# A change to a kernel

A Trainium2 kernel in raw Bass. Each change is traced through the code before it is run; then its result is given, and at the end why.

## The inputs

From the reference program:

~~~python
D_MODEL = 1024
BATCH = 1
SEQ = 1024
DEPTH = 2
CHUNK = 64
CONV_W = 4
EPS = 1e-6
F32 = jnp.float32
GDN_HEADS = 4
GDN_DK = 128
GDN_DV = 128
GDN_W = GDN_HEADS * GDN_DV
SSD_HEADS = 16
SSD_P = 64
SSD_N = 128
SSD_GROUPS = 2
SSD_W = SSD_HEADS * SSD_P
RET_HEADS = 4
RET_DK = 128
RET_DV = 128
RET_W = RET_HEADS * RET_DV
ROPE_BASE = 10000.0
MIX_W = GDN_W + SSD_W + RET_W
GDN_SIZES = [GDN_HEADS * GDN_DK, GDN_HEADS * GDN_DK, GDN_W, GDN_W, GDN_HEADS, GDN_HEADS]
SSD_SIZES = [SSD_W, SSD_GROUPS * SSD_N, SSD_GROUPS * SSD_N, SSD_W, SSD_HEADS]
RET_SIZES = [RET_HEADS * RET_DK, RET_HEADS * RET_DK, RET_W, RET_W]
IN_SIZES = GDN_SIZES + SSD_SIZES + RET_SIZES
N_IN = sum(IN_SIZES)
GDN_CONV_CH = 2 * GDN_HEADS * GDN_DK + GDN_W
SSD_CONV_CH = SSD_W + 2 * SSD_GROUPS * SSD_N
kernel_name = "hybrid_gdn_ssd_retention_parallel_groups"
_drawn_inputs = setup_inputs
def setup_inputs(seed: int = 0) -> dict:
    key = jax.random.key(seed)
    ks = jax.random.split(key, 16)
    nrm = jax.random.normal
    def inv_softplus_dt(k, shape):
        dt = jnp.exp(jax.random.uniform(k, shape, F32, np.log(1e-3), np.log(1e-1)))
        return dt + jnp.log(-jnp.expm1(-dt))
    return {
        "x": nrm(ks[0], (BATCH, SEQ, D_MODEL), F32),
        "pre_norm": 1.0 + 0.05 * nrm(ks[1], (DEPTH, D_MODEL), F32),
        "post_norm": 1.0 + 0.05 * nrm(ks[2], (DEPTH, D_MODEL), F32),
        "w_in": nrm(ks[3], (DEPTH, D_MODEL, N_IN), F32) * D_MODEL ** -0.5,
        "gdn_conv": nrm(ks[4], (DEPTH, CONV_W, GDN_CONV_CH), F32) * CONV_W ** -0.5,
        "gdn_A_log": jnp.log(jax.random.uniform(ks[5], (DEPTH, GDN_HEADS), F32, 1.0, 16.0)),
        "gdn_dt_bias": inv_softplus_dt(ks[6], (DEPTH, GDN_HEADS)),
        "gdn_norm": 1.0 + 0.05 * nrm(ks[7], (DEPTH, GDN_DV), F32),
        "ssd_conv": nrm(ks[8], (DEPTH, CONV_W, SSD_CONV_CH), F32) * CONV_W ** -0.5,
        "ssd_conv_b": 0.02 * nrm(ks[9], (DEPTH, SSD_CONV_CH), F32),
        "ssd_A_log": jnp.log(jax.random.uniform(ks[10], (DEPTH, SSD_HEADS), F32, 1.0, 16.0)),
        "ssd_dt_bias": inv_softplus_dt(ks[11], (DEPTH, SSD_HEADS)),
        "ssd_D": 1.0 + 0.1 * nrm(ks[12], (DEPTH, SSD_HEADS), F32),
        "ssd_norm": 1.0 + 0.05 * nrm(ks[13], (DEPTH, SSD_W), F32),
        "ret_norm": 1.0 + 0.05 * nrm(ks[14], (DEPTH, RET_DV), F32),
        "w_out": nrm(ks[15], (DEPTH, MIX_W, D_MODEL), F32) * MIX_W ** -0.5,
    }
def setup_inputs(seed=0):
    import zlib
    import numpy as np
    out = dict(_drawn_inputs(seed))
    spreads = {}
    factors = {'gdn_norm': 2.947, 'ret_norm': 3.054, 'ssd_conv_b': 3.076}
    for name, (base, spread) in spreads.items():
        noise = np.random.default_rng([zlib.crc32(name.encode()), seed]).standard_normal(out[name].shape)
        drawn = base * np.exp(spread * noise) if base else spread * noise
        out[name] = __import__('jax').numpy.asarray(drawn.astype(out[name].dtype))
    for name, factor in factors.items():
        out[name] = (out[name] * factor).astype(out[name].dtype)
    return out
~~~

## The kernel

This version passes the check below. Parts that the changes do not touch are left out, as marked.

~~~python
from contextlib import ExitStack
import numpy as np
import concourse.bass as bass
from concourse import mybir
ALU = mybir.AluOpType
ACT = mybir.ActivationFunctionType
F32 = mybir.dt.float32
F32R = mybir.dt.float32r
P = 128
D, SEQ, DEPTH = 1024, 1024, 2
HALF = 512
NT = HALF // P
KD = D // P
PARTS = DEPTH * SEQ // HALF
EPS = 1e-6
GH, SH, RH = 4, 16, 4
SG, SP = 2, 64
HG = SH // SG
DK = 128
NDEC = GH + SH
NSM = GH + NDEC
LEVELS = 7
# ... lines 23 to 29 stand in the diff
N_GDN_PC, N_GZ, N_BC, N_SZ, N_SX, N_RET = 6, 2, 2, 2, 2, 8
PIECES = ([("gz", 0)] + [("gdn", i) for i in range(3)] + [("bc", i) for i in range(N_BC)] + [("gz", 1)]
          + [("gdn", i) for i in range(3, N_GDN_PC)]
          + [(k, g, i) for g in range(SG) for k, n in (("sx", N_SX), ("sz", N_SZ)) for i in range(n)]
          + [("ret", i) for i in range(N_RET)])
AT = {piece: i for i, piece in enumerate(PIECES)}
def m_of(piece, half):
    return {"gdn": 0, "bc": 12}.get(piece[0], 16 + 4 * piece[1]) + 2 * piece[-1] + half
NTH = {m: n for n, m in enumerate(m_of(piece, half) for piece in PIECES if piece[0] in ("gdn", "bc", "sx") for half in range(2))}
# ... lines 39 to 41 left out
UNITS = D // PC
SLOTS = 2
# ... lines 44 to 50 left out
C_BLK = C_LEV + (LEVELS - FIRST) * 128
# ... lines 52 to 60 left out
def constants():
# ... lines 62 to 82 left out
    half = DK // 2
    inv = (np.float32(10000.0) ** (-np.arange(half, dtype=np.float32) / half)).astype(np.float32)
    ang = (np.arange(SEQ, dtype=np.float32)[:, None] * inv[None, :]).astype(np.float32).astype(np.float64)
    ang = ang.reshape(SEQ // P, P, half).transpose(1, 0, 2)
    rope = np.zeros((SEQ // HALF, P, ROPE), np.float32)
    for i in range(SEQ // HALF):
        a = ang[:, i * NT:(i + 1) * NT]
# ... lines 90 to 110 stand in the diff
        out += [("bc_turn", p, g), ("x_turn", p, g), ("ssd_l", p, g, 0)]
        for c in range(NT):
            out += [("ssd_l", p, g, c + 1)] * (c + 1 < NT) + [("ssd_y", p, g, c)]
    for h in range(RH):
        out += [("ret_turn", p, h), ("ret_s", p, h)] + [("ret_o", p, h, c) for c in range(NT)]
    return out
def side_steps(step):
    k, p = step[:2]
    if k in ("gdn_o", "ret_o") and step[3] == NT - 1:
# ... lines 120 to 169 left out
                        add(("cum_turn", p))
                if (i, half) == (0, 1):
                    add(("small", p))
    return out
# ... lines 174 to 179 stand in the diff
    def run(engine, work, *after, shared=False):
        begin = max([clock[engine], clock["port"] if shared else 0] + [at.get(e, 0) for e in after])
        clock[engine] = begin + work
        if shared:
            clock["port"] = begin + work - 100
        return clock[engine] + 60
    def act(work, *after, table=None):
# ... lines 187 to 189 left out
        return run("act", work, *after)
    def dma(work, *after):
        return run("dma", work, *after) + 1700
    def load_piece(n, after=()):
        for half in range(2):
            at["w_in", n, half] = dma(MB if n // len(PIECES) % 2 else MB // 2, *after)
    def needs(step):
# ... lines 197 to 214 left out
        if k == "out":
            return [("mixT", p, r[0], 2 * r[2] + 1), ("unit", out_no(step))]
        if k == "split_out":
            return [("raw", out_no(step)), ("kept", out_no(step) - 2)]
# ... lines 219 to 225 stand in the diff
            return [("base", p, r[0], r[1] - 1)]
        if k == "gdn_p":
            return [("x", p, *r)]
        if k == "gdn_xx":
            return [("pp", p, *r), ("xt", p, *r)]
        if k == "gdn_s":
            return [("state", p, r[0], r[1] - 1), ("kq", p, r[0])] if r[1] else [("kq", p, r[0])]
        if k == "gdn_v":
            return [("resid", p, *r), ("xt", p, r[0], LEVELS, r[1] // 2), ("vb", p, r[0])]
        if k == "gdn_o":
            return [("vhat", p, *r), ("kdc", p, r[0])]
        if k == "gdn_fin1":
            return [("gdn_oo", p, r[0]), ("gate", p, AT["gz", r[0] // 2])]
# ... lines 239 to 277 left out
    def play(step):
        k, p = step[:2]
        r = step[2:]
        after = needs(step)
        pe = lambda w: run("pe", w, *after, "banks")
        dve = lambda w, *e: run("dve", w, *e)
        both = lambda w, *e: run("dve", w, *e, shared=True)
        pool = lambda w, *e: run("pool", w, *e, shared=True)
        def mark(name, time):
            at[name] = time
# ... lines 288 to 357 left out
        elif k == "out":
            mark("n", pe(UNIT))
            if r[2] == NT // 2 - 1:
# ... lines 361 to 364 left out
                if r[:2] == (GROUPS - 1, UNITS - 1):
                    at["xf", p, 0] = clock["pe"] + 5500 if p < PARTS - 1 else 0
            mark(("acc", p, r[2]) if r[0] == GROUPS - 1 and r[1] == UNITS - 1 else "n", dve(640, "n"))
        elif k == "gdn_decay":
            mark("n", dve(1040, *after))
            mark(("et", p, r[0]), act(600, "n", table="exp"))
        elif k == "gdn_turn":
# ... lines 372 to 376 left out
            mark(("kdc", p, r[0]), dve(640))
        elif k == "gdn_gram":
            mark("n", pe(4 * LINE))
# ... lines 380 to 399 stand in the diff
        elif k == "gdn_p":
            h, lv, j = r
            if FIRST < lv < LEVELS - 1:
                mark(("xt", *step[1:]), dve(370, *after))
            mark("n", pe(2 * LINE))
            mark(("pp", *step[1:]), dve(380, "n"))
            if lv == LEVELS - 1:
                after = []
                mark("n", pe(2 * TURN))
                mark(("xt", *step[1:]), act(340, "n"))
        elif k == "gdn_xx":
            h, lv, j = r
            mark("n", pe(2 * LINE))
            mark(("x", p, h, lv + 1, j) if lv < LEVELS - 1 else ("xt", p, h, LEVELS, j), dve(380, "n"))
# ... lines 414 to 432 left out
        elif k in ("gdn_fin2", "ret_fin2"):
# ... lines 434 to 518 left out
    done, smalls = {("small", -1)}, -1
    sides = {k: [] for k in ("ssd", "fin", "norm", "post", "scale", "split", "unit")}
# ... lines 521 to 525 left out
    turns = [s for p in range(PARTS) for g in range(GROUPS)
# ... lines 527 to 536 left out
    def emit(step):
        plan.append(step)
        at["banks"] = bank_due(step)
        play(step)
        done.add(step)
        for pool, tag in bank_uses(step):
            if pool == "mix":
                held.append(tag)
                if (step[0], tag[-1]) != ("gdn_open", "v"):
                    at["emptied", tag] = clock["act" if emptied_by_act(step, tag) else "dve"] + 60
        if step[0] == "gdn_x0":
            at["emptied", ("gdn_open", *step[1:], "v")] = clock["dve"] + 60
        if step[0] == "split_small":
            nonlocal smalls
            smalls = step[1]
            order.append(("small", step[1]))
        if step[0] == "split_out" or step[0] == "out" and step[1] % 2 and step[4] == 0 and out_no(step) < TAIL:
            order.append(("out", *step[1:4]))
        for chain, s in side_steps(step):
            sides[chain].append(s)
        if step[0] == "out" and step[4] == NT // 2 - 1:
            p, u = divmod(out_no(step) + 2, GROUPS * UNITS)
            if p % 2 == 0 and p < PARTS:
                sides["unit"].append(("split_out", p, *divmod(u, UNITS)))
        if step[0] == "mix_turn":
            if step[1:3] == (PARTS - 1, GROUPS - 1):
                outs.extend(("out", *step[1:3], u, tp) for tp in range(NT // 2) for u in range(UNITS))
            elif step[2] or step[3] == GH - 1:
                outs.extend(("out", *step[1:3], u, tp) for u in range(UNITS) for tp in range(NT // 2))
    def known(step):
        k, p = step[:2]
# ... lines 568 to 582 stand in the diff
                "ssd_l": lambda: ("gdn_fin1", p, GH - 1),
                "ssd_y": lambda: ("ssd_mask", p, *r),
                "mix_turn": lambda: (("gdn_fin3", p, r[-1]), ("ssd_norm3", p, 0), ("ssd_norm3", p, 1), ("ret_fin3", p, RH - 1))[r[0]],
                "ret_turn": lambda: ("proj", p, AT["ret", 2 * r[0] + 1], 1, Q - 1),
                "ret_o": lambda: ("ret_fin3", p, r[0] - 1) if r[0] and not r[1] else None}.get(k)
        need = need and need()
        if k == "final" and p < PARTS - 1:
            need = ("out", p, GROUPS - 1, UNITS - 1, NT // 2 - 1)
        if k == "ssd_y" and ("proj", p, AT["sz", r[0], N_SZ - 1], 1, Q - 1) not in done:
            return False
        if k == "split_out" and not (ring_free() and out_no(step) == sum(u[0] == "out" for u in order)):
            return False
        if k == "x_turn" and r[0] == 0 and ("gdn_fin1", p, GH - 1) not in done:
            return False
        if k == "ret_turn" and r[0] == 0 and ("ssd_norm3", p, SG - 1) not in done:
            return False
# ... lines 599 to 606 stand in the diff
        if side and due(side) <= now:
            next(q for q in sides.values() if q and q[0] == side).pop(0)
            emit(side)
            continue
        if turns and known(turns[0]) and due(turns[0]) <= now + NEAR and not outs:
            emit(turns.pop(0))
            continue
        step = mix[mix_at] if mix_at < len(mix) and known(mix[mix_at]) else None
        if step and due(step) <= now + NEAR:
# ... lines 616 to 623 stand in the diff
        front_needs = [n for n in front[front_at][1] if n not in done] if front_at < len(front) else [None]
        if front_at < len(front) and front[front_at][0][0] == "split_small" and not ring_free():
            front_needs.append(("ring", ))
        wait = due(step) - now if step else OUT_WAIT + 1
        late = not front_needs and due(front[front_at][0]) > now + LATE
        stuck = any(n and n[0] not in ("split", "rescale") for n in front_needs) or front_at == len(front)
        unit = outs[0] if outs and ("small", smalls) in done and (outs[0][2] or not outs[0][1] or ("final", outs[0][1] - 1, NT - 1) in done) and (outs[0][1] % 2 or ("split_out", *outs[0][1:4]) in done) else None
        if unit and unit[1:3] == (PARTS - 1, GROUPS - 2):
            if front_at < len(front) and not stuck and len(outs) <= KEEP or front_at == len(front) and step and wait < HOLD:
                unit = None
        if unit and due(unit) <= now + NEAR and (late or stuck or wait > OUT_WAIT and apart >= APART):
            emit(outs.pop(0))
            apart = 0
        elif not front_needs and (not late or not (step or unit)):
            apart += front[front_at][0][0] == "proj"
            emit(front[front_at][0])
            front_at += 1
        elif front_needs and front_needs[0] and front_needs[0][0] in ("split", "rescale"):
# ... lines 642 to 648 stand in the diff
    return plan
def emptied_by_act(step, tag):
    k = step[0]
    return (k in ("small", "small2", "cum_turn", "x_turn") or k == "gdn_p" and tag != step
            or (k, tag[-1]) in (("gdn_turn", "q"), ("gdn_s", "q"), ("bc_turn", 0), ("ret_turn", "k")))
def half_after(p, i, half):
    return ("proj", p, i + half, 1 - half, Q - 1)
# ... lines 656 to 668 stand in the diff
def out_no(step):
    return (step[1] * GROUPS + step[2]) * UNITS + step[3]
def unit_split_no(u):
    return u - GROUPS * UNITS * ((u // (GROUPS * UNITS) + 1) // 2)
def split_no(n):
    return n - len(PIECES) * ((n // len(PIECES) + 1) // 2)
def loads_done(n):
    return sum(32 if m // len(PIECES) % 2 else 16 for m in range(n % W_RING, n + 1, W_RING))
def kept_done(n):
    return sum(32 for m in range(n % W_RING, n + 1, W_RING) if m // len(PIECES) % 2 == 0)
def slot_of(p, i, half):
    kind = PIECES[i][0]
    if kind == "gdn":
# ... lines 682 to 687 left out
def slot_reader(n):
    p, j = divmod(n, 10)
    if j < 4:
        return ("gdn_open", p, j)
# ... lines 692 to 697 left out
def frees(p, i, half):
    need = []
    n = slot_of(p, i, half)
    if n is not None and n >= SLOTS:
        need.append(slot_reader(n - SLOTS))
    g = gate_of(p, i)
    if g is not None and g >= 2:
        need.append(("mix_turn", p, 0, 2 * PIECES[i][2] + 1) if g % 4 == 2 else ("mix_turn", (g - 2) // 4, (g - 2) % 4))
    if PIECES[i][0] == "bc" and p:
        need.append(("ssd_y", p - 1, SG - 1, NT - 1))
    return need
def no_state(step):
    return step[1] % 2 == 0 and step[3] == 0
def bank_uses(step):
    k = step[0]
    if k == "norm":
        return [("mix", (*step, j)) for j in range(2)]
    if k in ("small", "small_turn", "small2", "cum_turn", "gdn_xx", "gdn_v"):
        return [("mix", step)]
    if k == "gdn_p":
        return [("mix", step)] + [("mix", (*step, "t"))] * (step[3] == LEVELS - 1)
# ... lines 719 to 747 left out
def hybrid_kernel(nc, x, w_in, w_small, w_out, cons, rope, pars, rows, post_norm, out):
# ... lines 749 to 761 left out
    with ExitStack() as ctx:
# ... lines 763 to 767 left out
        at = -(-(SBUF - nc.sbuf_bytes_remaining) // 32) * 32
# ... lines 769 to 786 left out
        slot = sb("slot", SLOTS, 4 * HALF)
# ... lines 788 to 807 left out
        xrs, ssr, frs, sss = sb("xrs", 2), sb("ssr", NT), sb("frs", NT), sb("sss", 2 * NT)
        wk = sb("wk", 12, NT, P)
        et = sb("et", GH, NT, P)
# ... lines 811 to 821 stand in the diff
        bt = flat[:, 0:512].rearrange("p (c n) -> p c n", c=NT)
        gT = flat[:, 512:1024].rearrange("p (c n) -> p c n", c=NT)
        xt = flat[:, 1024:3072].rearrange("p (c n) -> p c n", c=NT)
# ... lines 825 to 851 left out
        pars_in, rows_in, later = sem("pars_loaded"), sem("rows_loaded"), sem("later_consts_loaded")
# ... lines 853 to 865 left out
        S = {n: sem(n) for n in names}
# ... lines 867 to 874 left out
        def bank4(tag, n=NT):
            return bank(tag).rearrange("p (c n) -> p c n", c=n)
        def wait_filled(eng, tag):
            eng.wait_ge(filled[bank_of[tag]], use_of[tag] + 1)
        def wait_emptied(eng, tag):
            eng.wait_ge(emptied[bank_of[tag]], use_of[tag] + 1)
        def empty(ins, tag):
            ins.then_inc(emptied[bank_of[tag]], 1)
# ... lines 883 to 980 left out
        def _(sp):
            for _, n, key in loads:
                kind, p = key[:2]
                if kind == "later":
                    sp.dma_start(con[:, C_LEV:], cons[:, C_LEV:]).then_inc(later, 16)
                    for l in range(1, DEPTH):
                        sp.dma_start(par[:, l, :], pars[l]).then_inc(later, 16)
                elif kind == "x":
                    if n >= NT:
                        wait_filled(sp, ("norm", (n - 2) // NT, (n - 2) % NT, 1))
                    if p and key[2] < 2:
                        wait_filled(sp, ("ssd_y", p - 1, SG - 1, NT - 1, "w"))
# ... lines 993 to 1018 left out
                elif kind == "et_rows":
                    sp.wait_ge(cum_stored, 16 * (p + 1))
                    if p:
                        wait_filled(sp, ("ssd_y", p - 1, SG - 1, NT - 1, "w"))
                        sp.wait_ge(S["ssd_ygated"], NT * SG * p)
# ... lines 1024 to 1040 left out
                elif kind == "in":
# ... lines 1042 to 1044 left out
                    for j in range(2):
                        cols = slice(j * KD * PC // 2, (j + 1) * KD * PC // 2)
                        if p % 2 == 0:
                            sp.dma_start(wr[:, n % W_RING, cols], w_in[p // 2, key[2]][:, cols]).then_inc(w_in_sem[n % W_RING][j], 16)
                        else:
                            sp.dma_start(w_hi[:, n % W_RING, cols].bitcast(F32), w_split[key[2], 0][:, cols]).then_inc(w_in_sem[n % W_RING][j], 16)
                            sp.dma_start(w_lo[:, n % W_RING, cols].bitcast(F32), w_split[key[2], 1][:, cols]).then_inc(w_in_sem[n % W_RING][j], 16)
# ... lines 1052 to 1069 left out
                elif kind == "tail":
                    for v in range(W_RING):
                        wait_filled(sp, ("proj", PARTS - 1, len(PIECES) - 1 - v, 1))
# ... lines 1073 to 1088 left out
            for t in range(NT):
                sp.wait_ge(x_stored[t], 16 * PARTS)
# ... lines 1091 to 1093 left out
        def wsm_parts(p):
            r, n = unit_no["small", p] % 2, KD * NSM
            both = wo_parts[:, r, n:3 * n].rearrange("p (k e n) -> p k e n", k=KD, e=2)
            return wo[:, r, 0:n].rearrange("p (k n) -> p k n", k=KD), both
        @block.tensor
        def _(pe):
            last_use = {}
            def opened(tag):
                if use_of[tag]:
                    pe.wait_ge(emptied[bank_of[tag]], use_of[tag])
                return bank(tag)
            def close(ins, tag):
                ins.then_inc(filled[bank_of[tag]], 1)
            def mm(o, a, b, start=True, stop=True):
                return nc.tensor.matmul(o, a, b, start=start, stop=stop)
            def turn(o, a):
                return nc.tensor.transpose(o, a, ident)
            pe.wait_ge(loaded, 16)
            for s in plan:
# ... lines 1113 to 1122 left out
                elif k == "small":
                    b = opened(s)
                    both = wsm_parts(p)[1]
# ... lines 1126 to 1210 left out
                elif k == "gdn_turn":
                    h = s[2]
                    n = 10 * p + h
                    pe.wait_ge(S["silu_done"], 24 * p + NTH[3 * h + 1] + 1)
# ... lines 1215 to 1229 left out
                elif k == "gdn_open":
                    h = s[2]
                    own = slot[:, (10 * p + h) % SLOTS, :]
                    pe.wait_ge(S["silu_done"], 24 * p + NTH[3 * h + 2] + 1)
# ... lines 1234 to 1243 left out
                elif k == "gdn_p":
                    h, lv, j = s[2:]
                    if lv == FIRST:
                        pe.wait_ge(S["gdn_xt"], GH * p + h + 1)
                    else:
                        wait_emptied(pe, ("gdn_xx", p, h, lv - 1, j))
# ... lines 1250 to 1252 left out
                    close(i, s)
                    if lv == LEVELS - 1:
                        tag = (*s, "t")
                        b = opened(tag)
                        for c in range(2):
                            i = turn(b[:, c * P:(c + 1) * P], X[:, 2 * j + c, :])
                        close(i, tag)
                elif k == "gdn_xx":
                    h, lv, j = s[2:]
                    wait_emptied(pe, ("gdn_p", *s[1:]))
                    if lv == LEVELS - 1:
                        wait_emptied(pe, ("gdn_p", *s[1:], "t"))
                    elif lv > FIRST:
# ... lines 1266 to 1272 stand in the diff
                    h, c = s[2:]
                    if c:
                        wait_emptied(pe, ("gdn_o", p, h, c - 1))
                    pe.wait_ge(S["gdn_kq"], GH * p + h + 1)
                    for name, src in (("k", kr), ("q", qr)):
                        tag = (*s, name)
                        close(mm(opened(tag)[:, 0:P], src[:, c, :], st_g[:, h, :]), tag)
                elif k == "gdn_v":
                    h, c = s[2:]
                    wait_emptied(pe, ("gdn_xx", p, h, LEVELS - 1, c // 2))
                    if no_state(s):
# ... lines 1284 to 1290 stand in the diff
                    if c == 0:
                        opened(oo)
                        wait_emptied(pe, ("gdn_open", p, h, "a"))
                        wait_emptied(pe, ("gdn_turn", p, h, "k"))
                    wait_emptied(pe, ("gdn_v", p, h, c))
                    b = opened(s)[:, 0:P]
                    close(mm(b, kdc[h % 2][:, c, :], vhat[:, c % 2, :]), s)
                    i = mm(bank(oo)[:, c * P:(c + 1) * P], att[:, c, :], vhat[:, c % 2, :])
                    if c == NT - 1:
                        close(i, oo)
# ... lines 1301 to 1307 left out
                elif k == "mix_turn":
# ... lines 1309 to 1311 left out
                    else:
                        pe.wait_ge(S["ssd_mixed"], SG * p + s[2])
# ... lines 1314 to 1319 left out
                elif k == "bc_turn":
                    pe.wait_ge(S["silu_done"], 24 * p + NTH[15] + 1)
# ... lines 1322 to 1332 left out
                elif k == "x_turn":
                    g = s[2]
                    n = 10 * p + 4 + g
                    pe.wait_ge(S["silu_done"], 24 * p + NTH[19 + 4 * g] + 1)
# ... lines 1337 to 1383 left out
                elif k == "ret_o":
# ... lines 1385 to 1388 left out
                    if c == 0:
                        opened(oo)
                        wait_emptied(pe, ("ret_s", p, h))
                        wait_emptied(pe, ("proj", p, AT["ret", 2 * h + 1], 1))
# ... lines 1393 to 1405 left out
        def _(dve):
            n_step = [0]
            def chain(ins):
                n_step[0] += 1
                ins.then_inc(dve_step, 1)
                dve.wait_ge(dve_step, n_step[0])
            tt, ts, stt = nc.vector.tensor_tensor, nc.vector.tensor_scalar, nc.vector.scalar_tensor_tensor
            blocks = lambda a: a.rearrange("p c (b n) -> p c b n", n=BASE)
            own_block = con[:, C_BLK:C_BLK + NBLK].unsqueeze(1).unsqueeze(3).broadcast_to([P, NT, NBLK, BASE])
# ... lines 1415 to 1427 left out
            for s in plan:
                k, p = s[0], s[1]
                l, first_half = p // 2, p % 2 == 0
                if k == "norm":
                    t = s[2]
                    for j in range(2):
                        tag = (*s, j)
                        wait_filled(dve, tag)
                        cols = slice(t * P, (t + 1) * P)
# ... lines 1437 to 1471 left out
                elif k == "proj":
                    i, half, q = s[2], s[3], s[4]
                    tag = s[:4]
                    if conv_at is not None:
# ... lines 1476 to 1484 left out
                        if j >= 1 and not odd:
                            stt(o, r[:, j:j + HALF], w[:, j:j + 1], o, ALU.mult, ALU.add).then_inc(S["conv_done"], 1)
# ... lines 1487 to 1529 left out
                elif k == "gdn_turn":
# ... lines 1531 to 1551 left out
                    empty(tt(kdc[h % 2], bank4(tag), over_cols(dec[:, 1, :, h]), ALU.mult), tag)
                elif k == "gdn_gram":
# ... lines 1554 to 1556 left out
                    if n == 0:
                        dve.wait_ge(later, 16 * DEPTH)
                    dve.wait_ge(S["gdn_exp"], n + 1)
                    wait_filled(dve, s)
                    for c in range(NT):
                        ins = stt(aT[:, c, :], bank4(s)[:, c, :], own[:, 0, c:c + 1], et[:, h, c, :], ALU.mult, ALU.mult)
# ... lines 1563 to 1590 stand in the diff
                    own = sc[:, n % 2]
                    dve.wait_ge(S["gdn_rstd"], n + 1)
                    tag = ("gdn_open", p, h, "v")
                    wait_filled(dve, tag)
                    empty(tt(vb, bank4(tag), over_cols(rs[:, 0:4]), ALU.mult), tag)
                    chain(ts(own[:, 2, :], rs[:, 4:8], DK ** -0.5, None, ALU.mult))
                    chain(tt(own[:, 3, :], own[:, 2, :], own[:, 2, :], ALU.mult))
# ... lines 1598 to 1603 stand in the diff
                            dve.wait_ge(S["gdn_xt"], GH * p + h + 1)
                        empty(tt(X[:, own], X[:, own], bank4(s)[:, 0:2], ALU.subtract), s)
                    else:
                        wait_emptied(dve, ("gdn_p", *s[1:], "t"))
# ... lines 1608 to 1625 stand in the diff
                        wait_filled(dve, tag)
                        empty(stt(resid[:, c % 2, :], bank(tag)[:, 0:P], dec[:, 0, c, h:h + 1], vb[:, c, :],
                                  ALU.mult, ALU.subtract), tag)
                elif k == "gdn_v":
                    h, c = s[2:]
                    wait_filled(dve, s)
                    empty(ts(vhat[:, c % 2, :], bank(s)[:, 0:P], sc[:, (GH * p + h) % 2, 0 if no_state(s) else 1, c:c + 1], None,
                             ALU.mult), s)
                elif k == "gdn_o":
# ... lines 1635 to 1638 left out
                    else:
                        if c:
                            wait_emptied(dve, ("gdn_o", p, h, c - 1))
                        empty(stt(st_g[:, h, :], st_g[:, h, :], dec[:, 2, c, h:h + 1], bank(s)[:, 0:P],
                                  ALU.mult, ALU.add), s)
                elif k == "gdn_fin1":
# ... lines 1645 to 1647 left out
                    wait_emptied(dve, ("gdn_s", p, h, NT - 1, "q"))
                    empty(tt(oq, oq, bank4(oo), ALU.add), oo)
                    wait_emptied(dve, oo)
                    wait_emptied(dve, ("proj", p, AT["gz", h // 2], 1))
                    g = gate[:, 4 * p % 2, :, h * P:(h + 1) * P]
                    tt(g, g, oq, ALU.mult).then_inc(S["o_gated"], 1)
                elif k == "gdn_fin2":
# ... lines 1655 to 1657 left out
                    dve.wait_ge(S["o_squares"], n + 1)
# ... lines 1659 to 1662 left out
                elif k == "gdn_fin3":
# ... lines 1664 to 1668 left out
                    dve.wait_ge(S["o_gated"], GH * p + h + 1)
                    tt(g, g, over_cols(ss[:, 6:10]), ALU.mult).then_inc(S["o_mixed"], 1)
                elif k == "ret_fin2":
                    n = 8 * p + 4 + s[2]
                    dve.wait_ge(S["o_squares"], n + 1)
# ... lines 1674 to 1676 left out
                elif k == "ret_fin3":
# ... lines 1678 to 1681 left out
                    wait_emptied(dve, ("proj", p, AT["ret", 2 * h + 1], 1))
# ... lines 1683 to 1723 left out
                elif k == "ssd_y":
# ... lines 1725 to 1750 left out
                    wait_emptied(dve, ("proj", p, AT["sz", g, N_SZ - 1], 1))
                    tt(gate[:, G % 2, c, :], yy, gate[:, G % 2, c, :], ALU.mult).then_inc(S["ssd_ygated"], 1)
                elif k == "ssd_norm2":
                    dve.wait_ge(S["ssd_squares"], SG * p + s[2] + 1)
                    mean_eps(sss[:, 0:NT], sss[:, NT:2 * NT], 512, "ssd_mean")
                elif k == "ssd_l":
# ... lines 1757 to 1765 left out
                    tt(v8(xdt[m % 2]), v8(xt[:, c, :]), per_head(dt[:, c, heads]), ALU.mult).then_inc(S["ssd_xdt"], 1)
# ... lines 1767 to 1790 left out
                elif k == "final":
# ... lines 1792 to 1800 left out
                    tt(acc[:, t, :], acc[:, t, :], xfin[:] if p < PARTS - 1 else x_last(t), ALU.add).then_inc(S["f_done"], 1)
        @block.scalar
        def _(act):
            A = nc.scalar.activation
            n_step = [0]
            def chain(ins):
                n_step[0] += 1
                ins.then_inc(act_step, 1)
                act.wait_ge(act_step, n_step[0])
# ... lines 1810 to 1819 left out
            for s in plan:
# ... lines 1821 to 1828 left out
                elif k == "rescale":
                    n = NT * p + s[2]
                    act.wait_ge(S["x_rstd"], n + 1)
                    A(x_tile(n), x_tile(n), ACT.Copy, scale=xrs[:, n % 2:n % 2 + 1]).then_inc(S["x_normed"], 1)
# ... lines 1833 to 1854 left out
                elif k == "mix_turn" and s[2] == 0:
                    wait_filled(act, s)
                    A(mixT_hi[:, s[3], :], bank(s), ACT.Copy).then_inc(S["mix_hi"], 1)
                elif k == "mix_turn":
                    for t in range(NT):
                        tag = (*s, t)
                        wait_filled(act, tag)
                        A(mixT_hi[:, :, t * P:(t + 1) * P], bank4(tag), ACT.Copy).then_inc(S["mix_hi"], 1)
                elif k == "split_out":
# ... lines 1864 to 1874 left out
                    for kk in range(4):
                        at = slice(kk * PC, (kk + 1) * PC)
                        q = Q_MIX + 4 * s[2] + kk
                        A(wo_hi[k_out % 2][:, at], wo[:, r, at], ACT.Copy, scale=par[:, l, q:q + 1]).then_inc(S["wo_hi_ready"], 1)
                elif k == "split_small":
                    loaded_unit(act, ("small", p))
                    w, both = wsm_parts(p)
                    A(both[:, :, 0], w, ACT.Copy).then_inc(S["wsm_hi_ready"], 1)
                elif k == "small2":
# ... lines 1884 to 1888 left out
                    A(dec[:, 1].rearrange("p t n -> p (t n)"), bank(s)[:, n:2 * n], ACT.Copy).then_inc(S["cum_ready"], 1)
# ... lines 1890 to 1895 left out
                elif k == "proj" and s[4] == Q - 1:
# ... lines 1897 to 1903 left out
                    if mt:
# ... lines 1905 to 1909 left out
                        A(raw[:, n % 2, 0:3], halo[:, m, :] if not first_half else con[:, C_ZERO:C_ZERO + 3], ACT.Copy)
                        if first_half:
                            act.wait_ge(act_step, n_step[0]) if n_step[0] else None
                            A(halo[:, m, :], bank(tag)[:, HALF - 3:HALF], ACT.Copy)
# ... lines 1914 to 1919 stand in the diff
                        else:
                            ins = A(dst, raw[:, n % 2, 0:HALF], ACT.Copy, scale=w0)
                        ins.then_inc(S["conv_begun"], 1)
# ... lines 1923 to 1945 left out
                elif k == "gdn_turn":
# ... lines 1947 to 1952 left out
                    tag = (*s, "q")
                    wait_filled(act, tag)
                    empty(A(junk[:, 0, :], bank(tag), ACT.Square), tag)
# ... lines 1956 to 1966 stand in the diff
                    wait_emptied(act, ("gdn_oo", p, s[2]))
                    if n:
                        act.wait_ge(S["o_mean"], n)
                    A(fjunk[:], oq.rearrange("p c n -> p (c n)"), ACT.Square).then_inc(S["o_squares"], 1)
                elif k == "ret_fin1":
# ... lines 1972 to 1975 left out
                    A(fjunk[:], bank(oo), ACT.Square).then_inc(S["o_squares"], 1)
                elif k == "bc_turn":
                    tag = (*s, 0)
                    wait_filled(act, tag)
                    wait_filled(act, ("ssd_y", p, 0, NT - 1, "w") if s[2] else ("gdn_o", p, GH - 1, NT - 1))
                    empty(A(bt, bank4(tag), ACT.Copy), tag)
                elif k == "x_turn":
                    g = s[2]
                    if g == 0:
                        act.wait_ge(S["o_gated"], GH * (p + 1))
                        act.wait_ge(S["o_squares"], 8 * p + GH)
                    if SG * p + g:
                        act.wait_ge(S["ssd_xd"], NT * (SG * p + g))
                        act.wait_ge(S["ssd_xdt"], NT * (SG * p + g))
# ... lines 1990 to 2021 left out
                elif k == "ret_turn":
# ... lines 2023 to 2029 left out
                    else:
                        act.wait_ge(S["ssd_mixed"], SG * (p + 1))
                    if (p, h) == (0, 0):
                        act.wait_ge(later, 16 * DEPTH)
                    A(rkd, v[:, :, 1, :], ACT.Copy, scale=con[:, C_KD + h:C_KD + h + 1]).then_inc(S["ret_kd"], 1)
# ... lines 2035 to 2043 left out
        def _(pool):
            tt, ts = nc.gpsimd.tensor_tensor, nc.gpsimd.tensor_scalar
            n_step = [0]
            def chain(ins):
                n_step[0] += 1
                ins.then_inc(pool_step, 1)
                pool.wait_ge(pool_step, n_step[0])
            pool.wait_ge(loaded, 16)
            for s in plan:
# ... lines 2053 to 2061 left out
                elif k == "gdn_turn":
                    n = GH * p + s[2]
                    pool.wait_ge(S["gdn_sums"], n + 1)
                    if n:
                        wait_emptied(pool, ("gdn_open", (n - 1) // GH, (n - 1) % GH, "v"))
                    tt(rs[:, 0:8], gss[:, :], pw2, ALU.pow).then_inc(S["gdn_rstd"], 1)
                elif k == "gdn_open":
                    h = s[2]
                    if h:
                        wait_filled(pool, ("gdn_s", p, h - 1, NT - 1, "q"))
                    elif p:
                        wait_filled(pool, ("ret_o", p - 1, RH - 1, NT - 1))
                    pool.wait_ge(S["silu_done"], 24 * p + NTH[3 * h + 2] + 1)
                    own = slot[:, (10 * p + h) % SLOTS, :]
                    nc.gpsimd.tensor_copy(kr.rearrange("p c n -> p (c n)"), own[:, HALF:2 * HALF])
                    nc.gpsimd.tensor_copy(qr.rearrange("p c n -> p (c n)"), own[:, 0:HALF]).then_inc(S["gdn_kq"], 1)
# ... lines 2078 to 2125 left out
                elif k == "split_small":
                    pool.wait_ge(S["wsm_hi_ready"], p + 1)
                    w, both = wsm_parts(p)
                    tt(both[:, :, 1], w, both[:, :, 0], ALU.subtract).then_inc(S["wsm_lo_ready"], 1)
def kernel(**inputs):
# ... lines 2131 to 2134 left out
    at = np.cumsum([0, 512, 512, 512, 512, 4, 4, 1024, 256, 256, 1024, 16, 512, 512, 512, 512])
    gq, gk, gv, gz, gb, ga, sx, sB, sC, sz, sdt, rq, rk, rv, rg = [w[:, :, a:b] for a, b in zip(at[:-1], at[1:])]
# ... lines 2137 to 2141 left out
    cols = [groups[piece[0]][:, :, place(piece) * PC:(place(piece) + 1) * PC] for piece in PIECES]
# ... lines 2143 to 2172 left out
~~~

## The check

Each version is built for the chip and then run in the instruction-level simulator with its race detector on. The run must end, and the outputs must be finite and agree with the reference within bounds. A version can fail by a data race, a semaphore race, a deadlock, NaN or inf, wrong values, a read of memory that it has not written, or a refusal by the build. The simulator fills memory that was never written with NaN and refuses most reads of bytes that still belong to an earlier tile.

## Change 1, to the kernel above

~~~diff
--- before.py
+++ after.py
@@ -23,7 +23,6 @@
 BASE = 8
 FIRST = BASE.bit_length() - 1
 NBLK = P // BASE
-COLUMNS = 4
 TAPS = 4
 GROUPS = 4
 PC = 256
@@ -90,21 +89,24 @@
         rope[i, :, :NT * half] = np.cos(a).reshape(P, -1)
         rope[i, :, NT * half:] = np.concatenate([-np.sin(a), np.sin(a)], axis=-1).reshape(P, -1)
     return c, rope
-def base_columns(j):
-    return range(COLUMNS * (j - 2), min(COLUMNS * (j - 1), BASE - 1))
-BASE_STEPS = 2 + -(-(BASE - 1) // COLUMNS)
+def base_parts():
+    copies = [("copy", range(i, min(i + 3, BASE))) for i in range(0, BASE, 3)]
+    columns = [("column", range(i, min(i + 2, BASE - 1))) for i in range(0, BASE - 1, 2)]
+    return [("mask", ()), ("sum", ()), *copies, *columns, ("spread", ()), ("turn", ())]
+BASE_PARTS = base_parts()
+BASE_END = len(BASE_PARTS) - 1
+def inverse_steps(p):
+    return [(name, p, h, k, j) for h in range(GH) for k in range(FIRST, LEVELS) for name in ("gdn_p", "gdn_xx") for j in range(2)]
 def ahead_steps(p):
     out = []
     for h in range(GH):
         out += [("gdn_decay", p, h), ("gdn_turn", p, h), ("gdn_gram", p, h)]
-        out += [("gdn_base", p, h, j) for j in range(BASE_STEPS)]
+        out += [("gdn_base", p, h, j) for j in range(BASE_END + 1)]
     return out
 def mixing_steps(p):
     out = []
     for h in range(GH):
         out += [("gdn_open", p, h), ("gdn_x0", p, h)]
-        for k in range(FIRST, LEVELS):
-            out += [(name, p, h, k, j) for name in ("gdn_p", "gdn_xx") for j in range(2)]
         for c in range(NT):
             out += [("gdn_s", p, h, c), ("gdn_v", p, h, c), ("gdn_o", p, h, c)]
     for g in range(SG):
@@ -174,6 +176,7 @@
 def make_plan():
     mix = [s for p in range(PARTS) for s in mixing_steps(p)]
     pre = [s for p in range(PARTS) for s in ahead_steps(p)]
+    inv = [s for p in range(PARTS) for s in inverse_steps(p)]
     front = front_steps()
     plan, at, outs, tail = [], {}, [], []
     clock = {"pe": 0, "act": 0, "dve": 0, "pool": 0, "port": 0, "dma": 0, "table": None}
@@ -219,7 +222,7 @@
         if k in ("gdn_decay", "gdn_turn"):
             return [("et_in", p) if k == "gdn_decay" else ("silu", 24 * p + NTH[3 * r[0] + 1])]
         if k == "gdn_open":
-            return [("base", p, r[0], BASE_STEPS - 1), ("silu", 24 * p + NTH[3 * r[0] + 2])]
+            return [("silu", 24 * p + NTH[3 * r[0] + 2])]
         if k == "cum_turn":
             return [("small2", p)]
         if k == "gdn_base":
@@ -380,20 +383,22 @@
             mark(("base", p, r[0], -1), dve(1370, "n", ("et", p, r[0])))
         elif k == "gdn_open":
             mark("n", pe(4 * TURN + 4 * LINE))
-            both(800, *after)
-            mark("a", dve(720))
-            for i in range(2):
-                at["xt", p, r[0], FIRST, i] = at["x", p, r[0], FIRST, i] = at["a"]
             dve(690, "n")
             mark(("kq", p, r[0]), pool(1400, *after))
         elif k == "gdn_base":
-            j = r[1]
-            if j == 0:
-                mark("n", dve(1600, *after))
-            elif j == 1:
-                mark("n", dve(BASE * (230 + 2 * BASE), *after))
+            part, cols = BASE_PARTS[r[1]]
+            if part in ("mask", "spread"):
+                mark("n", both(900, *after))
+            elif part == "sum":
+                mark("n", dve(900, *after))
+            elif part == "copy":
+                mark("n", dve(len(cols) * (230 + 2 * BASE), *after))
+            elif part == "column":
+                mark("n", dve(len(cols) * 2 * (150 + 2 * BASE), *after))
             else:
-                mark("n", dve(len(base_columns(j)) * 2 * (150 + 2 * BASE), *after))
+                mark("n", dve(720, *after))
+                for i in range(2):
+                    at["xt", p, r[0], FIRST, i] = at["x", p, r[0], FIRST, i] = at["n"]
             mark(("base", p, *r), at["n"])
         elif k == "gdn_x0":
             mark(("vb", p, r[0]), dve(900, "rstd"))
@@ -568,15 +573,20 @@
         r = step[2:]
         if k == "gdn_turn" and r[0] and ("gdn_x0", p, r[0] - 1) not in done:
             return False
+        if k == "gdn_turn" and r[0] > 1 and ("gdn_o", p, r[0] - 2, NT - 1) not in done:
+            return False
         if k == "gdn_decay" and r[0] == 0 and p and ("ret_o", p - 1, RH - 1, NT - 1) not in done:
             return False
         need = {"gdn_turn": lambda: half_after(p, AT["gdn", (3 * r[0] + 1) // 2], (3 * r[0] + 1) % 2),
-                "gdn_open": lambda: half_after(p, AT["gdn", (3 * r[0] + 2) // 2], (3 * r[0] + 2) % 2) if ("gdn_base", p, r[0], BASE_STEPS - 1) in done else ("gdn_base", p, r[0], BASE_STEPS - 1),
+                "gdn_open": lambda: half_after(p, AT["gdn", (3 * r[0] + 2) // 2], (3 * r[0] + 2) % 2) if ("gdn_turn", p, r[0]) in done else ("gdn_turn", p, r[0]),
+                "gdn_x0": lambda: ("gdn_fin3", p, r[0] - 2) if r[0] > 1 else None,
+                "gdn_s": lambda: ("gdn_fin1", p, r[0] - 1) if r[0] and r[1] == 0 else None,
+                "gdn_v": lambda: ("gdn_xx", p, r[0], LEVELS - 1, r[1] // 2),
                 "gdn_gram": lambda: ("gdn_p", p, r[0] - 1, LEVELS - 1, 1) if r[0] else None,
                 "gdn_decay": lambda: ("cum_turn", p),
                 "split_out": lambda: ("small2", p) if r == (0, 0) else ("final", p - 1, NT - 1) if r == (0, 1) and p
                 else ("split_small", p + 1) if r == (GROUPS - 1, 1) else None,
-                "gdn_p": lambda: ("gdn_fin1", p, r[0] - 1) if r[1:] == (FIRST, 0) and r[0] else None,
+                "gdn_p": lambda: ("gdn_base", p, r[0], BASE_END),
                 "gdn_fin1": lambda: ("proj", p, AT["gz", r[0] // 2], 1, Q - 1),
                 "bc_turn": lambda: half_after(p, AT["bc", N_BC - 1], 1),
                 "x_turn": lambda: half_after(p, AT["sx", r[0], N_SX - 1], 1),
@@ -599,8 +609,8 @@
         return need is None or need in done
     def due(step):
         return max([at.get(e, 0) for e in needs(step)] + [bank_due(step)])
-    mix_at = pre_at = front_at = apart = 0
-    while mix_at < len(mix) or pre_at < len(pre) or front_at < len(front) or outs or turns or any(sides.values()):
+    mix_at = inv_at = pre_at = front_at = apart = 0
+    while mix_at < len(mix) or inv_at < len(inv) or pre_at < len(pre) or front_at < len(front) or outs or turns or any(sides.values()):
         now = clock["pe"]
         ready = [q[0] for q in sides.values() if q and known(q[0])]
         side = min(ready, key=due) if ready else None
@@ -616,8 +626,13 @@
             mix_at += 1
             emit(step)
             continue
+        inverse = inv[inv_at] if inv_at < len(inv) and known(inv[inv_at]) else None
+        if inverse and due(inverse) <= now + NEAR:
+            inv_at += 1
+            emit(inverse)
+            continue
         ahead = pre[pre_at] if pre_at < len(pre) and known(pre[pre_at]) else None
-        if ahead and due(ahead) <= now + NEAR:
+        if ahead and due(ahead) <= now + (AHEAD if ahead[0] == "gdn_base" else NEAR):
             pre_at += 1
             emit(ahead)
             continue
@@ -642,7 +657,7 @@
             chain = sides["split" if front_needs[0][0] == "split" else "scale"]
             emit(chain.pop(0))
         else:
-            later = [x for x in (step, ahead, side, unit, *turns[:1], *([] if front_needs else [front[front_at][0]])) if x and known(x)]
+            later = [x for x in (step, inverse, ahead, side, unit, *turns[:1], *([] if front_needs else [front[front_at][0]])) if x and known(x)]
             later = [due(x) for x in later if due(x) < FAR]
             assert later, (mix[mix_at:mix_at + 1], front[front_at:front_at + 1], front_needs)
             clock["pe"] = max(now + 1, min(later))
@@ -656,13 +671,14 @@
 GATE_WAIT = 0
 TABLE_WAIT = 1500
 NORM_WAIT = 3000
-OUT_WAIT = 1500
+OUT_WAIT = 4000
 LATE = 1000
 SPLIT_FROM = 6
 APART = 12
-KEEP = 4
+KEEP = 8
 HOLD = 500
 NEAR = 0
+AHEAD = 700
 FAR = 1e12
 SLICE, LINE, TURN, UNIT, TABLE, MB = 705, 224, 109, 24 * 119, 1283, 3200
 TAIL = (PARTS * GROUPS - 1) * UNITS
@@ -811,11 +827,12 @@
         base = sb("base", 3, NT, BASE)
         junk = sb("junk", 2, 512)
         fjunk = sb("fjunk", 512)
-        X, XT, PP, rep0, kr, kdc0, vb, kdc1, aT, att, qr = (wk[:, i] for i in range(11))
+        X, XT0, oq, XT1, kr, kdc0, vb, kdc1, aT, att, qr = (wk[:, i] for i in range(11))
         kdc = (kdc0, kdc1)
-        oq = PP
+        XTs = (XT0, XT1)
+        PP, more = (slot[:, i, 3 * HALF:4 * HALF].rearrange("p (c n) -> p c n", c=NT) for i in (1, 0))
         cols_x, diag, step_t = (base[:, i] for i in range(3))
-        copies = [half.rearrange("p c n -> p (c n)").rearrange("p (j c n) -> p j c n", c=NT, n=BASE) for half in (rep0, X)]
+        copies = [half.rearrange("p c n -> p (c n)").rearrange("p (j c n) -> p j c n", c=NT, n=BASE) for half in (X, more)]
         copy_of = lambda j: copies[j // (P // BASE)][:, j % (P // BASE)]
         resid, vhat = wk[:, 11, 0:2], wk[:, 11, 2:4]
         flat = wk[:, :, :, :].rearrange("p a c n -> p (a c n)")
@@ -1266,7 +1283,7 @@
                         pe.wait_ge(S["gdn_turned"], 2 * ((LEVELS - 2 - FIRST) * (GH * p + h) + lv - FIRST - 1) + j + 1)
                     b = opened(s)
                     for c in range(2):
-                        left, right = (XT, PP) if lv < LEVELS - 1 else (PP, XT)
+                        left, right = (XTs[h % 2], PP) if lv < LEVELS - 1 else (PP, XTs[h % 2])
                         i = mm(b[:, c * P:(c + 1) * P], left[:, 2 * j + c, :], right[:, 2 * j + c, :])
                     close(i, s)
                 elif k == "gdn_s" and not no_state(s):
@@ -1284,7 +1301,7 @@
                         wait_emptied(pe, ("gdn_open", p, h, "v"))
                     else:
                         wait_emptied(pe, ("gdn_s", p, h, c, "k"))
-                    close(mm(opened(s)[:, 0:P], XT[:, c, :], vb[:, c, :] if no_state(s) else resid[:, c % 2, :]), s)
+                    close(mm(opened(s)[:, 0:P], XTs[h % 2][:, c, :], vb[:, c, :] if no_state(s) else resid[:, c % 2, :]), s)
                 elif k == "gdn_o":
                     h, c = s[2:]
                     oo = ("gdn_oo", p, h)
@@ -1563,28 +1580,32 @@
                     empty(ins, s)
                 elif k == "gdn_open":
                     h = s[2]
-                    chain(tt(blocks(XT), cols_x.unsqueeze(2).broadcast_to([P, NT, NBLK, BASE]), own_block, ALU.mult))
-                    nc.vector.transpose(X.rearrange("p c n -> p (c n)"), XT.rearrange("p c n -> p (c n)")).then_inc(S["gdn_xt"], 1)
                     tag = (*s, "a")
                     wait_filled(dve, tag)
                     empty(tt(att, bank4(tag), et[:, h], ALU.mult), tag)
                 elif k == "gdn_base":
                     h, j = s[2:]
-                    if j == 0:
+                    part, at = BASE_PARTS[j]
+                    if part == "mask":
                         wait_emptied(dve, ("gdn_gram", p, h))
                         chain(tt(blocks(X), blocks(aT), own_block, ALU.mult))
+                    elif part == "sum":
                         nc.vector.tensor_copy(cols_x, over_rows(con[:, C_EYE:C_EYE + BASE]))
                         chain(nc.vector.tensor_reduce(diag, X.rearrange("p c (b n) -> p c n b", n=BASE), mybir.AxisListType.X, ALU.add))
-                    elif j == 1:
-                        for i in range(BASE):
+                    elif part == "copy":
+                        for i in at:
                             ins = nc.vector.stream_shuffle(copy_of(i).rearrange("p c n -> p (c n)"), diag.rearrange("p c n -> p (c n)"),
                                                            [q // BASE * BASE + i for q in range(32)])
                         chain(ins)
-                    else:
-                        for i in base_columns(j):
+                    elif part == "column":
+                        for i in at:
                             n = BASE - 1 - i
                             chain(tt(step_t[:, :, i + 1:], copy_of(i)[:, :, i + 1:], cols_x[:, :, i:i + 1].broadcast_to([P, NT, n]), ALU.mult))
                             chain(tt(cols_x[:, :, i + 1:], cols_x[:, :, i + 1:], step_t[:, :, i + 1:], ALU.subtract))
+                    elif part == "spread":
+                        chain(tt(blocks(XTs[h % 2]), cols_x.unsqueeze(2).broadcast_to([P, NT, NBLK, BASE]), own_block, ALU.mult))
+                    else:
+                        nc.vector.transpose(X.rearrange("p c n -> p (c n)"), XTs[h % 2].rearrange("p c n -> p (c n)")).then_inc(S["gdn_xt"], 1)
                 elif k == "gdn_x0":
                     h = s[2]
                     n = GH * p + h
@@ -1598,6 +1619,7 @@
                 elif k == "gdn_xx":
                     h, lv, j = s[2:]
                     own = slice(2 * j, 2 * j + 2)
+                    XT = XTs[h % 2]
                     wait_filled(dve, s)
                     if lv < LEVELS - 1:
                         if lv == FIRST:
@@ -1608,18 +1630,18 @@
                         empty(tt(XT[:, own], XT[:, own], bank4(s)[:, 0:2], ALU.subtract), s)
                 elif k == "gdn_p":
                     own = slice(2 * s[4], 2 * s[4] + 2)
+                    XT = XTs[s[2] % 2]
                     if FIRST < s[3] < LEVELS - 1:
                         wait_emptied(dve, ("gdn_xx", *s[1:3], s[3] - 1, s[4]))
                         nc.vector.transpose(XT[:, own].rearrange("p c n -> p (c n)"), X[:, own].rearrange("p c n -> p (c n)")).then_inc(S["gdn_turned"], 1)
                     wait_filled(dve, s)
-                    if s[3:] == (FIRST, 0) and s[2]:
-                        dve.wait_ge(S["o_gated"], GH * p + s[2])
-                        dve.wait_ge(S["o_squares"], 8 * p + s[2])
                     mask = con[:, C_LEV + (s[3] - FIRST) * P:C_LEV + (s[3] - FIRST + 1) * P]
                     empty(tt(PP[:, own], bank4(s)[:, 0:2], over_rows(mask, 2), ALU.mult), s)
                 elif k == "gdn_s":
                     h, c = s[2:]
                     if no_state(s):
+                        if h:
+                            dve.wait_ge(S["o_squares"], 8 * p + h)
                         chain(nc.vector.memset(oq[:, c, :], 0.0))
                     else:
                         tag = (*s, "k")
@@ -1914,6 +1936,11 @@
                         empty(A(raw[:, n % 2, 3:3 + HALF], bank(tag), ACT.Copy), tag)
                         wait_emptied(act, tag)
                         slot_wait(act, slot_of(p, i, half))
+                        if m == 19:
+                            act.wait_ge(S["gdn_xt"], GH * (p + 1))
+                        if m == 23:
+                            for j in range(2):
+                                wait_emptied(act, ("gdn_xx", p, GH - 1, LEVELS - 1, j))
                         w0 = par[:, l, Q_CONV + TAPS * m:Q_CONV + TAPS * m + 1]
                         if m >= 12:
                             ins = A(dst, raw[:, n % 2, 0:HALF], ACT.Identity, bias=par[:, l, Q_BIAS + m - 12:Q_BIAS + m - 11], scale=w0)
@@ -1956,11 +1983,13 @@
                 elif k == "gdn_p" and s[3] == LEVELS - 1:
                     tag = (*s, "t")
                     wait_filled(act, tag)
-                    empty(A(XT[:, 2 * s[4]:2 * s[4] + 2], bank4(tag)[:, 0:2], ACT.Copy), tag)
+                    empty(A(XTs[s[2] % 2][:, 2 * s[4]:2 * s[4] + 2], bank4(tag)[:, 0:2], ACT.Copy), tag)
                 elif k == "gdn_s" and not no_state(s):
                     h, c = s[2:]
                     tag = (*s, "q")
                     wait_filled(act, tag)
+                    if h and c < 2:
+                        act.wait_ge(S["o_gated"], GH * p + h)
                     empty(A(oq[:, c, :], bank(tag)[:, 0:P], ACT.Copy, scale=dec[:, 0, c, h:h + 1]), tag)
                 elif k == "gdn_fin1":
                     n = 8 * p + s[2]
~~~

### Trace

1. Hunks in order.
 - Constants: `COLUMNS` goes. `base_parts()` splits the base inverse into mask, sum, 3 copy groups, 4 column groups, spread and turn. The level steps leave `mixing_steps` for a third list, `inv`.
 - Planner: `gdn_open` needs only silu; costs, `known` rules, the loop and the thresholds alter.
 - Buffers: `XT` becomes `XT0`/`XT1` (wk 1 and 3), `oq` gets wk 2 to itself, `PP` is quarter 3 of slot 1, `more` is quarter 3 of slot 0, and copies go to X.
 - PE, DVE and ACT use `XTs[h % 2]`. DVE loses the `o_gated`/`o_squares` waits in `gdn_p` and gains `o_squares` at the memset. ACT gains waits at m 19, m 23 and in `gdn_s`.

2. Base parts. BASE = 8 gives copies 0-2, 3-5, 6-7; columns 0-1, 2-3, 4-5, 6; 11 parts, `BASE_END` = 10. A copy is 4*8 = 32 elements, so `P // BASE` = 16 copies fit one half. Indices 0..7 all land in `copies[0]`, which is X, and `more` is never written. X holds the masked block when copying starts? The reduce into `diag` is chained first, so the mask is spent. Columns use `cols_x`, `step_t` and X. Other DVE steps may run between parts, and the one that could touch X is the inverse of h-1. `gdn_gram` needs `("gdn_p", p, r[0] - 1, LEVELS - 1, 1)`, and the last-level `gdn_xx` writes only XT. Numerically the sequence is the old one.

3. X against PE. Could PE still read X of head h-1 (the last "t" turns) when mask(h) writes it? PE issues gram(h) after them, and the Trainium skill says matmuls complete in program order. DVE waited for gram's filled count before emptying it. Ordered. The same argument covers `aT`.

4. XT by parity. Spread(2) writes XT0, which PE reads in gdn_v(0, c). The new rule puts gdn_turn(2) after gdn_o(0, 3), gram(2) follows on PE, and mask(2) stands behind its filled count. XT1 repeats this for heads 1 and 3. `kdc[h % 2]` is protected by the same rule: its write follows the PE turn, which follows gdn_o(h-2). `XT` is assigned locally in both DVE branches that use it.

5. `PP` in slot 1. A GDN head uses quarters 0..2 (q, k, v), so quarter 3 is idle then. SSD x fills four: m 16..19 in slot (10p+4)%2 = 0, m 20..23 in slot 1. So m 23 overwrites PP. ACT waits there for both last `gdn_xx` of head 3 to be emptied, which follows PE's reads and DVE's writes. In the next part, DVE's first PP write follows gdn_p(p+1, 0), which PE issues after x_turn and ret_o of part p. Between heads, DVE has waited for gdn_xx(h-1, last, j) filled before it rewrites PP.

6. The new ACT waits and deadlock. At m 23 the piece sz(0,1) comes earlier in PIECES and needs mix_turn(p, 0, 3) by `frees`, if `gate_of` gives it gate 2 mod 4; head 3 is then finished in the plan. At m 19 the wait is `gdn_xt >= 4(p+1)`, the turn part of head 3, while `frees` asks only gdn_open(p, 2). Could the plan place m 19 before gdn_base(p, 3, 10)? ACT would then block before work that base needs. After gdn_open(2) come 4 halves of projection, at 705 ns a slice, about 22 us if Q = 8. In that time must fall the rest of inverse 2 (some 8 us) and base 3 (about 8 us plus DVE sharing). Inverse and ahead steps go before front steps in the loop, so the order favours base 3, though by timing and not by rule. Q is left out, so this remains a risk.

7. `oq`. Readers for head h-1 are DVE fin1 and the ACT square. `gdn_s(h, 0)` now needs gdn_fin1(h-1) in the plan. Even p: DVE memset of c = 0 waits `o_squares >= 8p+h`, reached by head h-1's square. ACT's first write, at c = 1, waits `o_gated >= 4p+h`, and c = 2, 3 stand behind it. Odd p: c = 0 waits. The square for h-1 waits `o_mean >= 8p+h-1`, from fin2(h-2), and x0(h) needs fin3(h-2), so no cycle appears for h >= 2. For h = 1 it needs the previous part's last fin2, which depends on the side queue's printed FIFO; the lines that place it are partly left out.

8. `sc` alternates by n%2; gdn_x0(h) now waits in the plan for fin3(h-2), whose DVE product follows the chain using that half. `vb` and `att` are written after open(h) is filled, hence after PE's gdn_v and gdn_o of h-1.

9. gdn_open no longer follows gram. DVE reads `et[:, h]` in open without `gdn_exp`; gram was the waiter. Can open(h) come first? For h >= 1, gram(h) is free at gdn_p(h-1, last), and open(h) waits for four gdn_v/gdn_o of h-1. For h = 0, turn(0) is known when m 2 is projected and open(0) when m 3 is, with gram between if decay was on time. A late `et_in` could bring turn and open together, since mix is tried before ahead. The lines placing cum_turn are left out. The same ordering matters for gram's reading of the slot, freed by open. The usual schedule has gram first.

10. Overlays. bt = wk 0, gT = wk 1, xt = wk 2..5. bt waits gdn_o(3, 3) filled; x_turn waits `o_gated` and `o_squares` of all four heads, which follow the XT1 reads. For p+1, spread writes wk 1 or 3 behind gram(p+1), issued after the last ret_o.

11. Weighing. The riskiest new access is PP in slot 1, closed by `wait_emptied(act, ("gdn_xx", p, GH - 1, LEVELS - 1, j))` at m 23. Orders that rest on the planner's timing include base 3 before m 19 (deadlock otherwise) and gram before open (possibly a race otherwise). Both look kept by the printed costs and priorities. The forecast is a pass; deadlock and data race are the main alternatives.

Verdict before the run: it passes the check (chance of passing: 69 in 100).

### Result

The version deadlocked.

~~~text
DeadlockException: Deadlock detected!
simulate(): machine quiescent with 15 timeline(s) still parked — deadlock:
  Core 0: ACT waits for DVE, DVE waits for ACT.
  Core 0: ACT is stuck at I-24520 (Activation, kernel.py:1946): gdn_xt (Sem178) is 3 and must be >= 4. DVE I-18632 (StreamTranspose, kernel.py:1608) would add 1, but comes 32 instructions after I-18580, where DVE is stuck; 12 more i
~~~

## Trying a fix

Step 6 found this: the Activation at 1946 carries m 19's wait, `gdn_xt` is 3 against 4, and head 3's transpose at 1608 lies behind DVE's stop. `more` is never written, so that wait protects nothing. The m 23 wait needs a plan rule; so does step 9's gram order.

~~~diff
--- before.py
+++ after.py
@@ -579,5 +579,5 @@
             return False
         need = {"gdn_turn": lambda: half_after(p, AT["gdn", (3 * r[0] + 1) // 2], (3 * r[0] + 1) % 2),
-                "gdn_open": lambda: half_after(p, AT["gdn", (3 * r[0] + 2) // 2], (3 * r[0] + 2) % 2) if ("gdn_turn", p, r[0]) in done else ("gdn_turn", p, r[0]),
+                "gdn_open": lambda: half_after(p, AT["gdn", (3 * r[0] + 2) // 2], (3 * r[0] + 2) % 2) if ("gdn_gram", p, r[0]) in done else ("gdn_gram", p, r[0]),
                 "gdn_x0": lambda: ("gdn_fin3", p, r[0] - 2) if r[0] > 1 else None,
                 "gdn_s": lambda: ("gdn_fin1", p, r[0] - 1) if r[0] and r[1] == 0 else None,
@@ -720,4 +720,6 @@
     if g is not None and g >= 2:
         need.append(("mix_turn", p, 0, 2 * PIECES[i][2] + 1) if g % 4 == 2 else ("mix_turn", (g - 2) // 4, (g - 2) % 4))
+    if PIECES[i] == ("sx", SG - 1, N_SX - 1) and half:
+        need += [("gdn_xx", p, GH - 1, LEVELS - 1, j) for j in range(2)]
     if PIECES[i][0] == "bc" and p:
         need.append(("ssd_y", p - 1, SG - 1, NT - 1))
@@ -1937,6 +1939,4 @@
                         wait_emptied(act, tag)
                         slot_wait(act, slot_of(p, i, half))
-                        if m == 19:
-                            act.wait_ge(S["gdn_xt"], GH * (p + 1))
                         if m == 23:
                             for j in range(2):
~~~

All eight copies lie in X, so m 19 meets no new access without its wait. `frees` now plans both last `gdn_xx` of head 3 before m 23, and `gdn_open` follows gram, whose `gdn_exp` wait covers `et`. Neither rule closes a cycle, since the inverse needs no later SSD piece and what `gdn_gram` of a head needs does not include that head's `gdn_open`. What remains is a race in part 1 or later that the deadlock hid; a pass is likelier than not. Chance of passing: 77 in 100.

The patched version failed with a data race.

~~~text
RaceCondition: Single-core race (core 0)
WRITE(wk) without proper synchronization with prior op READ(wk) which is Activation instruction #576, but this WRITE is only synchronized with Activation instructions through #574.
Prior Instruction I-25225 : ACT Activation wait:S[o_mean]>=8 out=[dt.float32@fjunk_set:[[512, 128], [1, 512]]] in=[dt.float32@wk_set+1024:[[6144, 128], [1, 512]], 0, 1, 0] func=ActivationFunctionType.Square  update:S[o_squares]++1
Current Instruction I-25228 : ACT Activation wait:S[o_gated]>=5 out=[dt.float32@wk_set+1024:[[6144, 128], [1, 128]]] in=[dt.float32@ps_set+1536:[[4096, 128], [1, 128]], 0, dt.float32@dec_set+1:[[240, 128], [1, 1]], 0] func=ActivationFunctionType.Copy  update:S[emptied3]++1
~~~

### A second try, on top of the first

The first fault is gone: the run reaches part 1, and a race that the deadlock hid now shows. ACT #576 is head 0's Square in `gdn_fin1`: it waits `o_mean` 8, reads `oq` and raises `o_squares`. I-25228 is `gdn_s` of head 1 at c = 0; its `o_gated` 5 is 4 * 1 + 1. That counts DVE's product, not the Square, and covers ACT only through #574. The change removed DVE's early waits on both counters and gave ACT only one. ACT must also wait `o_squares` for 8p + h, 9 here, before its first write of `oq`. The even-part memset has the mirror slip: it waits for the Square but not for DVE's own product that reads `oq`, so it gets `o_gated` too.

~~~diff
--- before.py
+++ after.py
@@ -1645,4 +1645,5 @@
                         if h:
                             dve.wait_ge(S["o_squares"], 8 * p + h)
+                            dve.wait_ge(S["o_gated"], GH * p + h)
                         chain(nc.vector.memset(oq[:, c, :], 0.0))
                     else:
@@ -1990,4 +1991,5 @@
                     wait_filled(act, tag)
                     if h and c < 2:
+                        act.wait_ge(S["o_squares"], 8 * p + h)
                         act.wait_ge(S["o_gated"], GH * p + h)
                     empty(A(oq[:, c, :], bank(tag)[:, 0:P], ACT.Copy, scale=dec[:, 0, c, h:h + 1]), tag)
~~~

The Square of head h-1 raises `o_squares` to 8p + h and the product raises `o_gated` to 4p + h. The plan places `gdn_fin1` of h-1 before `gdn_s` of h, so both counts precede the waits and no cycle arises. Both readers of `oq` are then covered in odd and even parts. What stays open is another hidden race later in part 1, or where a later part is ordered differently. Chance of passing: 77 in 100.

The patched version passed the check.

The run confirms that both reported faults are gone; the patched version was not run on a chip. The cure gives up the m 19 wait, which guarded only `more`, a view that nothing writes or reads, and some freedom to place m 23 and `gdn_open`. The memset's "mirror slip" is unproven: the first try's run passed part 0, where the memset runs, without that `o_gated` wait.

## Why change 1 failed

`plan` fixes each engine's order, so a wait is safe if its producer is planned first, or if nothing the producing engine runs up to it needs later work of the waiting engine. At m 19 `frees` asked only for `gdn_open(p, 2)`; this is inferred from `n = 10 * p + 4 + g` in `x_turn`, since most of `slot_of` and the call of `frees` are left out. The step at which DVE stood is likely the convolution waiting for `conv_begun`. Before the change ACT had no such wait.

The second rule: an overwrite of `oq` needs the completion of every reader, even one on the same engine. A counter raised by one engine's reader does not by itself speak for a reader on another engine. Before the change DVE waited for both counters in `gdn_p` at `FIRST`, ahead of the level products. PE's later waits on emptied banks, and ACT's wait on the filled `"q"` bank, carried that order to ACT's write. With the inverse moved ahead and `oq` in its own buffer, nothing carries the Square's completion to ACT's first write in odd parts, so there ACT needs the Square's count itself, or an explicit drain.

A chip would hang at the first fault as well: the Trainium skill's page on hangs lists unsatisfiable semaphore waits, and ScalarE and VectorE queues are strict FIFO.

The trace in hindsight. Step 6 asked "Could the plan place m 19 before gdn_base(p, 3, 10)?", found no rule, judged that "the order favours base 3" and left the rest as a risk. Step 11 then said of this order and of gram before open that "Both look kept by the printed costs and priorities"; for base 3 that was false. List order helps only for steps already due: inverse steps need `due(inverse) <= now + NEAR` with `NEAR = 0`, base steps get `AHEAD = 700`, and otherwise a front step whose needs are met can be emitted.

Its work estimate was also short. `gdn_open` needs only `gdn_turn` and no longer the last base part, so head 2's base may still be pending after `gdn_open(p, 2)`. The 22 us rested on an assumed Q.

Step 2 had noted that `more` is never written; applied at m 19, that shows the wait bought nothing. Step 6's m 23 argument leaned on the unprinted `gate_of`; the patched version states that order as a rule, and step 9's gram order too.

Step 7 named both readers of `oq`, then accepted "Odd p: c = 0 waits", although that wait covers only the product in `gdn_fin1`. Checking each reader against its own counter would have shown the Square uncovered.

To carry over. When a change adds a semaphore wait to an engine whose stream comes from a planner, check that a planner rule emits the producer first, or that nothing the producing engine runs up to it needs later work of the waiting engine; cost estimates and list priority guarantee neither. Check also that the view the wait guards is ever used. When a buffer is overwritten, match every reader, same-engine ones included, to a wait or an explicit drain that covers it, or to an order that other waits carry from its completion.
